# A change to a kernel

A Trainium2 kernel in Tile for eight cores. Each change is traced through the code before it is run; then its result is given, and at the end why.

## The inputs

From the reference program:

~~~python
D_MODEL = 1024
BATCH = 1
SEQ = 1024
DEPTH = 1
CHUNK = 64
NORM_EPS = 1e-6
MIX_WIDTH = D_MODEL
POOL_WIDTH = MIX_WIDTH // 2
POOL_WINDOWS = (2, 4, 8, 16)
POOL_GROUPS = len(POOL_WINDOWS)
POOL_GROUP_DIM = POOL_WIDTH // POOL_GROUPS
GDN_HEAD_DIM = 128
GDN_WIDTH = MIX_WIDTH - POOL_WIDTH
GDN_HEADS = GDN_WIDTH // GDN_HEAD_DIM
CONV_WIDTH = 4
SPLIT_POINTS = (POOL_WIDTH, POOL_WIDTH + GDN_WIDTH, POOL_WIDTH + 2 * GDN_WIDTH, POOL_WIDTH + 3 * GDN_WIDTH, POOL_WIDTH + 4 * GDN_WIDTH, POOL_WIDTH + 4 * GDN_WIDTH + GDN_HEADS)
IN_PROJ_COLS = POOL_WIDTH + 4 * GDN_WIDTH + 2 * GDN_HEADS
PEER_HEADS = 8
PEER_N_KEYS = 128
PEER_N_EXPERTS = PEER_N_KEYS * PEER_N_KEYS
PEER_QUERY_DIM = 256
PEER_HALF = PEER_QUERY_DIM // 2
PEER_TOPK = 16
PEER_TOKEN_BLOCK = 128
kernel_name = "hybrid_pool_gdn_peer_block"
~~~

The reference program's inputs, by name, type and shape, before any split over the cores:

~~~text
x: bfloat16 [1, 1024, 1024]
norm_mix_gain: bfloat16 [1, 1024]
w_in: bfloat16 [1, 1024, 2568]
conv_w: bfloat16 [1, 4, 1536]
a_log: bfloat16 [1, 4]
dt_bias: bfloat16 [1, 4]
gdn_out_gain: bfloat16 [1, 128]
w_pool: bfloat16 [1, 4, 128, 128]
b_pool: bfloat16 [1, 4, 128]
pool_scale: bfloat16 [1, 512]
w_out: bfloat16 [1, 1024, 1024]
norm_ffn_gain: bfloat16 [1, 1024]
peer_w_query: bfloat16 [1, 1024, 2048]
peer_sub_keys_1: bfloat16 [1, 8, 128, 128]
peer_sub_keys_2: bfloat16 [1, 8, 128, 128]
peer_expert_u: bfloat16 [1, 16384, 1024]
peer_expert_v: bfloat16 [1, 16384, 1024]
norm_final_gain: bfloat16 [1024]
~~~

## The kernel

This version passes the check below. Parts that the changes do not touch are left out, as marked.

~~~python
import numpy as np
import concourse.bass as bass
from concourse import mybir
F32 = mybir.dt.float32
F32R = mybir.dt.float32r
BF = mybir.dt.bfloat16
I32 = mybir.dt.int32
A = mybir.AluOpType
AF = mybir.ActivationFunctionType
AX = mybir.AxisListType
GRP = [list(range(8))]
P = 128
EPS = 1e-6
BIG = 1.0e9
WINS = (2, 4, 8, 16)
NC_CAND = 50
def input_shard_spec():
    sh = ("core_a", "core_b", "hbm")
    return {"peer_expert_u": (None, sh, None), "peer_expert_v": (None, sh, None)}
def _tailconsts():
    p = np.arange(P)
    pad = np.zeros((P, 136), np.float32)
    pad[p, 8 + 8 * (p % 16)] = 1.0
    blk = (p[:, None] // 8 == p[None, :] // 8).astype(np.float32)
    sel = (p[:, None] == p[None, :] % 8).astype(np.float32)
    return np.concatenate([pad, blk, sel], axis=1)
def _percore():
    out = np.zeros((8, 65), np.float32)
    for r in range(8):
        pos = r * P + np.arange(16)
        for g, w in enumerate(WINS):
            out[r, g * 16:(g + 1) * 16] = 1.0 / np.minimum(pos + 1, w)
        out[r, 64] = 0.0 if r == 0 else 1.0
    return out
def kernel(tc, ins, outs):
    nc = tc.nc
    V, S, PE, G, SY = nc.vector, nc.scalar, nc.tensor, nc.gpsimd, nc.sync
# ... lines 38 to 45 left out
    def psA(name="pa"):
        return ps.tile([P, 512], F32, name=name, tag="A", bufs=2)
    def psB(name="pb"):
        return ps.tile([P, 1024], BF, name=name, tag="BU", bufs=2)
    def psU(name="pu"):
        return ps.tile([P, 1024], BF, name=name, tag="BU", bufs=2)
    def psC(name="pc"):
        return ps.tile([P, 512], F32, name=name, tag="C", bufs=2)
    def psF(name="pf"):
        return ps.tile([P, 512], F32, name=name, tag="F", bufs=2)
    xr = pp.tile([P, 1024], BF, name="xr")
    front = tc.sbuf_pool(name="front", bufs=1)
    fp = front.__enter__()
    xh = fp.tile([16, 1024], BF, name="xh", tag="wideb", bufs=1)
    prm = fp.tile([56, P], BF, name="prm")
    prm2 = fp.tile([8, P], BF, name="prm2")
    pct = fp.tile([P, 4, 16], F32, name="pct")
    mask = fp.tile([16, 1], F32, name="mask")
    gvec = fp.tile([P, 8], BF, name="gvec")
    ogain = fp.tile([P, P], BF, name="ogain")
    w_ba = fp.tile([P, 8, 8], BF, name="w_ba")
    S.preload_act_table_set("natural_log_exp_and_others")
    SY.dma_start(out=xr[:], in_=x2[bass.ds(pid * P, P), :])
    SY.dma_start(out=xh[:], in_=x2[bass.ds(((pid + 7) % 8) * P + 112, 16), :])
    S.dma_start(out=prm[48:56, :], in_=ins["norm_mix_gain"][0].rearrange("(k c) -> k c", c=P))
    S.dma_start(out=mask[:], in_=pc_d[bass.ds(pid, 1), 64:65].rearrange("o f -> (o f)").partition_broadcast(16))
    S.dma_start(out=prm[0:48, :], in_=ins["conv_w"][0].rearrange("j (t c) -> (j t) c", c=P))
    iof = fp.tile([P, P], F32, name="iof", tag="rdgt", bufs=2)
# ... lines 74 to 80 left out
    def wslot(name):
        return pp.tile([P, 8, 512], BF, name=name, tag="wslot", bufs=6)
    def uaslot(name):
        return pp.tile([P, 4, 1024], BF, name=name, tag="ua", bufs=5)
    def agbuf(name):
        return pp.tile([P, 8, 1024], BF, name=name, tag="ag", bufs=1)
    wk, wv, wq, wp_, wz = (wslot(n) for n in ("w_k", "w_v", "w_q", "w_p", "w_z"))
    un = []
    def load_un(n, gate=None):
        for e in range(len(un), len(un) + n):
            t = fp.tile([P, 1024], BF, name="un", tag="un", bufs=NUN)
            if gate is not None:
                G.tensor_copy(t[0:1, 0:1], gate)
            SY.dma_start(out=t[:], in_=ins["peer_expert_u"][0, e * P:(e + 1) * P, :])
            un.append(t)
    def load_w(t, c0, parts=1):
        if parts == 2:
            for i in range(2):
                if i == 1:
                    SY.dma_start(out=w_ba[:], in_=w_in[:, 2560:2568].rearrange("(k p) c -> p k c", p=P))
                SY.dma_start(out=t[:, :, i * 256:(i + 1) * 256], in_=w_in[:, c0 + i * 256:c0 + (i + 1) * 256].rearrange("(k p) c -> p k c", p=P))
            return
        SY.dma_start(out=t[:], in_=w_in[:, c0:c0 + 512].rearrange("(k p) c -> p k c", p=P))
    wout = []
    def load_wout(i, gate=None):
        t = wslot("wout")
        tv_ = t[:].rearrange("p a b -> p (a b)").rearrange("p (k c) -> p k c", k=4)
        if gate is not None:
            G.tensor_copy(tv_[0:1, 0, 0:1], gate)
        SY.dma_start(out=tv_, in_=ins["w_out"][0, i * 512:(i + 1) * 512, :].rearrange("(k p) c -> p k c", p=P))
        wout.append(tv_)
    wqry = []
    def load_wqry(i, gate=None):
        t = wslot("wqry")
        if gate is not None:
            G.tensor_copy(t[0:1, 0, 0:1], gate)
        SY.dma_start(out=t[:], in_=ins["peer_w_query"][0, :, i * 512:(i + 1) * 512].rearrange("(k p) c -> p k c", p=P))
        wqry.append(t)
    NUN = 8
    load_w(wk, 1024, 2)
# ... lines 121 to 124 left out
    wpool = fp.tile([P, 4, P], BF, name="wpool")
    SY.dma_start(out=wpool[:], in_=ins["w_pool"][0].rearrange("g c d -> c g d"))
    load_wout(0)
    load_un(4)
    gffn = pp.tile([P, 1024], BF, name="gffn")
    SY.dma_start(out=gffn[:], in_=ins["norm_ffn_gain"][0].partition_broadcast(P))
    NT = 144
    ENG = mybir.EngineType
    man = tc.manual_schedule(engines={ENG.PE, ENG.DVE, ENG.Activation})
    man.__enter__()
    ident = pp.tile([P, P], BF, name="ident")
    V.tensor_scalar(out=ident[:], in0=iof[:], scalar1=0.0, scalar2=None, op0=A.is_equal)
    ident_f = fp.tile([P, P], F32, name="ident_f")
    V.tensor_scalar(out=ident_f[:], in0=iof[:], scalar1=0.0, scalar2=None, op0=A.is_equal)
    tri_f = fp.tile([P, P], F32, name="tri_f")
    V.tensor_scalar(out=tri_f[:], in0=iof[:], scalar1=0.0, scalar2=None, op0=A.is_ge)
    maskL = fp.tile([P, P], BF, name="maskL", tag="msk", bufs=1)
    V.tensor_scalar(out=maskL[:], in0=iof[:], scalar1=0.0, scalar2=BIG, op0=A.is_ge, op1=A.mult)
    maskU = fp.tile([P, P], BF, name="maskU")
    V.tensor_scalar(out=maskU[:], in0=iof[:], scalar1=0.0, scalar2=-BIG, op0=A.is_lt, op1=A.mult)
    ones = fp.tile([P, P], F32, name="ones")
    V.memset(ones[:], 1.0)
    nhalf = pp.tile([P, 8], F32, name="nhalf")
    V.memset(nhalf[:], -0.5)
    epsc = pp.tile([P, 1], F32, name="epsc")
    V.memset(epsc[:], EPS)
    onec = pp.tile([P, 1], F32, name="onec")
    V.memset(onec[:], 1.0)
    def rsq(dst, src, n, eps, eng=G):
        eng.tensor_scalar(out=dst, in0=src, scalar1=eps, scalar2=None, op0=A.add)
        G.tensor_tensor(out=dst, in0=dst, in1=nhalf[:, 0:n], op=A.pow)
    def rsq_act(dst, src):
        S.activation(out=dst, in_=src, func=AF.Ln, bias=epsc[0:dst.shape[0], :])
        S.activation(out=dst, in_=dst, func=AF.Exp, scale=-0.5)
    def spin(n):
        sp = psF("spin")
        for _ in range(n):
            PE.matmul(sp[:].rearrange("p (a b) -> p a b", a=4), lhsT=ident[:], rhs=ident[:].unsqueeze(1).to_broadcast([P, 4, P]), start=True, stop=True)
    spin(5)
    sqj = fp.tile([P, 1024], BF, name="sqj", tag="fv", bufs=1)
    rcol = fp.tile([P, 1], F32, name="rcol")
    rhal = fp.tile([16, 1], F32, name="rhal")
    V.tensor_scalar(out=xh[:], in0=xh[:], scalar1=mask[:], scalar2=None, op0=A.mult)
    S.activation(out=sqj[:], in_=xr[:], func=AF.Square, scale=1.0 / 32, accum_out=rcol[:])
    rsq_act(rcol[:], rcol[:])
    S.activation(out=sqj[0:16, :], in_=xh[:], func=AF.Square, scale=1.0 / 32, accum_out=rhal[:])
    rsq_act(rhal[:], rhal[:])
    prmT_ps = ps.tile([P, 1024], BF, name="prmtp", tag="F", bufs=2)
    PE.transpose(prmT_ps[:, 0:56], prm[:], ident[0:56, 0:56])
    prmT = fp.tile([P, 56], F32, name="prmT")
    V.tensor_copy(prmT[:], prmT_ps[:, 0:56])
    def convw(j, t):
        return prmT[:, j * 12 + t:j * 12 + t + 1]
    diag = fp.tile([P, 12, 4, P], BF, name="diag")
    def mkdiag(t0, eng, n=4):
        for t in range(t0, t0 + n):
            for j in range(4):
                if eng is S:
                    S.activation(out=diag[:, t, j, :], in_=ident[:], func=AF.Copy, scale=convw(j, t))
                else:
                    eng.tensor_scalar(out=diag[:, t, j, :], in0=ident[:], scalar1=convw(j, t), scalar2=None, op0=A.mult)
    mkdiag(7, G, 1)
    mkdiag(6, G, 1)
    xT = fp.tile([P, 8, NT], BF, name="xT")
# ... lines 189 to 199 left out
    rdg = fp.tile([P, NT], F32, name="rdg", tag="rdgt", bufs=2)
    V.tensor_scalar(out=rdg[:, 0:P], in0=ident_f[:], scalar1=rcol[:], scalar2=None, op0=A.mult)
    V.tensor_scalar(out=rdg[0:16, P:NT], in0=ident_f[0:16, 0:16], scalar1=rhal[:], scalar2=None, op0=A.mult)
    rbc = fp.tile([P, NT], F32, name="rbc")
    raw = fp.tile([P, 12, 132], BF, name="raw")
    def proj_tile(w, c, acc, i):
        for k in range(8):
            PE.matmul(acc[:, i * 132:(i + 1) * 132], lhsT=w[:, k, c * P:(c + 1) * P], rhs=xT[:, k, 12:NT], start=(k == 0), stop=(k == 7))
    def proj_evac(t0, b2, acc):
        V.tensor_tensor(out=raw[:, t0 + b2 * 2:t0 + b2 * 2 + 2, :], in0=acc[:, 0:264].rearrange("p (a t) -> p a t", a=2),
                        in1=rbc[:, 12:NT].unsqueeze(1).to_broadcast([P, 2, 132]), op=A.mult)
    def conv_mm(cps, t0, cs):
        for c in cs:
            for j in range(4):
                PE.matmul(cps[:, c * P:(c + 1) * P], lhsT=raw[:, t0 + c, 1 + j:1 + j + P], rhs=diag[:, t0 + c, j, :], start=(j == 0), stop=(j == 3))
    silu = {}
    def silu_tanh(nm, cps):
        th_ = fp.tile([P, 4, P], F32, name="th_" + nm, tag="fth", bufs=1)
        s_ = fp.tile([P, 4, P], BF, name="s_" + nm)
        cv = cps[:].rearrange("p (h d) -> p h d", h=4)
        S.activation(out=th_[:], in_=cv, func=AF.Tanh, scale=0.5)
        silu[nm] = s_
        return lambda: V.scalar_tensor_tensor(out=s_[:], in0=th_[:], scalar=1.0, in1=cv, op0=A.add, op1=A.mult)
    def silu_evac(nm, cps):
        silu_tanh(nm, cps)()
    def bc(t, n=4):
        return t.unsqueeze(2).to_broadcast([P, n, P])
    def mm4(out_ps, lhs, rhs, start=True, stop=True):
        for h in range(4):
            PE.matmul(out_ps[:, h * P:(h + 1) * P], lhsT=lhs[:, h, :], rhs=rhs[:, h, :], start=start, stop=stop)
    def v4(t):
        return t[:].rearrange("p (h d) -> p h d", h=4)
    def sscale(dst, src, cols):
        for h in range(4):
            S.activation(out=dst[:, h, :], in_=src[:, h, :], func=AF.Copy, scale=cols[:, h:h + 1])
    def mask_mm(acc, m):
        PE.matmul(acc[:].rearrange("p (a b) -> p a b", a=4), lhsT=ident[:], rhs=m[:].unsqueeze(1).to_broadcast([P, 4, P]), start=True, stop=False, skip_group_check=True)
    def gcum_mm(acc):
        for h in range(4):
            PE.matmul(acc[:, h * P:(h + 1) * P], lhsT=gbc[:, h, :], rhs=tri_f[:], start=False, stop=True, skip_group_check=True)
    sml = {}
    def small(name, n=4):
        sml[name] = fp.tile([P, n], F32, name=name)
        return sml[name]
# ... lines 244 to 249 left out
    gbc = fp.tile([P, 4, P], F32, name="gbc")
    mkdiag(4, S, 2)
    S.activation(out=ea[:], in_=gvec[:, 0:4], func=AF.Exp)
# ... lines 253 to 269 left out
    S.activation(out=ab8[:], in_=ab8[:], func=AF.Exp, scale=-1.0)
    S.activation(out=ab8[:], in_=ab8[:], func=AF.Ln, bias=onec[:])
# ... lines 272 to 274 left out
    GB = psC("GB")
# ... lines 276 to 291 left out
    DB = fp.tile([P, 4, P], F32, name="DB", tag="fdb", bufs=1)
    DTI = fp.tile([P, 4, P], F32, name="DTI")
    for h in range(4):
        S.activation(out=DB[:, h, :], in_=GB[:, h * P:(h + 1) * P], func=AF.Exp, bias=gcb[:, h:h + 1], scale=-1.0)
# ... lines 296 to 298 left out
    kT = fp.tile([P, 4, P], BF, name="kT")
# ... lines 300 to 303 left out
    sq = fp.tile([P, 4, P], BF, name="sq_", tag="sqb", bufs=1)
# ... lines 305 to 318 left out
        S.activation(out=dst[:], in_=src, func=AF.Exp)
    def nb(name):
        return fp.tile([P, 2, 2, P], BF, name=name, tag=name, bufs=2)
    Ps = [nb("Pm0"), nb("Pm1")]
    XTs = [fp.tile([P, 2, P], BF, name="XT%d" % g, tag="XT%d" % g, bufs=2) for g in range(2)]
# ... lines 324 to 333 left out
    XT = fp.tile([P, 4, P], BF, name="XT")
    uT = [uaslot("uT") for _ in range(4)]
    unext = [0]
    def u_tile(mode, psf=None):
        i = unext[0]
        unext[0] += 1
        dst = uT[i // 4][:, i % 4, :]
        tpu = (psf or psU)()
        for k in range(8):
            PE.transpose(tpu[:, k * P:(k + 1) * P], un[i][:, k * P:(k + 1) * P], ident[:])
        def ev():
            if mode == "S":
                S.copy(dst, tpu[:])
            elif mode == "V":
                V.tensor_copy(dst, tpu[:])
            else:
                V.tensor_copy(dst[:, 0:576], tpu[:, 0:576])
                S.copy(dst[:, 576:1024], tpu[:, 576:1024])
        return ev
    cdI = fp.tile([P, 4, P], BF, name="cdI")
    rw = fp.tile([P, 4, P], BF, name="rw")
    kd = fp.tile([P, 4, P], BF, name="kd")
    vb = fp.tile([P, 4, P], BF, name="vb", tag="bvb", bufs=1)
    ident2 = fp.tile([P, P], BF, name="ident2", tag="msk", bufs=1)
# ... lines 358 to 364 left out
    pT = fp.tile([P, 4, NT], F32, name="pT")
    fl = {}
    def pool_tile(g):
        if g % 2 == 0:
            fl["pp"] = psF("pps")
        acc, i = fl["pp"], g % 2
        for k in range(8):
            PE.matmul(acc[:, i * NT:(i + 1) * NT], lhsT=wp_[:, k, g * P:(g + 1) * P], rhs=xT[:, k, :], start=(k == 0), stop=(k == 7))
    def pool_evac(b2):
        V.tensor_tensor(out=pT[:, b2 * 2:b2 * 2 + 2, :], in0=fl["pp"][:, 0:2 * NT].rearrange("p (a t) -> p a t", a=2),
                        in1=rbc[:].unsqueeze(1).to_broadcast([P, 2, NT]), op=A.mult)
# ... lines 376 to 390 left out
    def apply_mm(g, nP):
        xp = psC("xp")
        old = XTs[g]
        for h in range(2):
            if g == 1:
                PE.matmul(xp[:, h * P:(h + 1) * P], lhsT=ident[:], rhs=old[:, h, :], start=True, stop=False)
            PE.matmul(xp[:, h * P:(h + 1) * P], lhsT=nP[:, 0, h, :], rhs=old[:, h, :], start=(g == 0), stop=True)
        return xp
    def apply_ev(g, xp, last):
        xv = xp[:, 0:256].rearrange("p (h d) -> p h d", h=2)
        old = XTs[g]
        if last:
            dst = XT[:, g * 2:g * 2 + 2, :]
        else:
            XTs[g] = fp.tile([P, 2, P], BF, name="XTn", tag="XT%d" % g, bufs=2)
            dst = XTs[g][:]
        if g == 0:
            V.tensor_tensor(out=dst, in0=xv, in1=old[:], op=A.add)
        else:
            S.copy(dst, xv)
# ... lines 411 to 435 left out
    for lev in range(6):
        last = lev == 5
        cur, nxt, xps = list(Ps), [None, None], []
        for g in range(2):
            if not last:
                nxt[g] = square(g, lev == 4)
            xps.append(apply_mm(g, cur[g]))
        for g in range(2):
            apply_ev(g, xps[g], last)
# ... lines 445 to 447 left out
    wn = fp.tile([P, 4, P], BF, name="wn")
    uu = fp.tile([P, 4, P], BF, name="uu")
    MN = fp.tile([P, 2, 4, P], BF, name="MN")
    def pair(lhs, rhs, dst, tile_fn):
        for g in range(2):
            acc = tile_fn("pair")
            for h in range(2):
                PE.matmul(acc[:, h * P:(h + 1) * P], lhsT=lhs[:, g * 2 + h, :], rhs=rhs[:, g * 2 + h, :], start=True, stop=True)
            (V.tensor_copy if g == 0 else S.copy)(dst[:, g * 2:g * 2 + 2], acc[:, 0:256].rearrange("p (h d) -> p h d", h=2))
# ... lines 457 to 461 left out
        PE.matmul(mps[:, h * P:(h + 1) * P], lhsT=wn[:, h, :], rhs=kd[:, h, :], start=False, stop=True, skip_group_check=True)
    V.tensor_copy(MN[:, 0], v4(mps))
    nps = psC("nps")
    mm4(nps, kd, uu)
    S.copy(MN[:, 1], v4(nps))
    ag1 = agbuf("ag1")
    with tc.collective(replica_groups=GRP, shared_outs=[ag1[:]], sems=1) as cc:
        cc.remote_dma_broadcast_einops(ag1[:], MN[:].rearrange("p a h d -> p (a h d)"), remote_sem=cc.sems[0], repeat="R p f -> S p R f")
        cc.wait_inc(cc.sems[0], 16, acquire=[ag1[:]])
    Sall = uaslot("Sall")[:].rearrange("p a (b h d) -> p (a b) h d", b=2, h=4)
    V.memset(Sall[:, 0], 0.0)
    qa0 = psF("qp")
    proj_tile(wq, 0, qa0, 0)
    proj_tile(wq, 1, qa0, 1)
    proj_evac(0, 0, qa0)
    qa1 = psA("qp")
    proj_tile(wq, 2, qa1, 0)
    proj_tile(wq, 3, qa1, 1)
    proj_evac(0, 1, qa1)
    pool_tile(0)
    pool_tile(1)
    pool_evac(0)
    cq = psF("convq")
    conv_mm(cq, 0, range(4))
    silu_evac("q", cq)
    q4 = silu["q"]
    pool_tile(2)
    pool_tile(3)
    pool_evac(1)
    GB2 = psC("GB2")
    mask_mm(GB2, maskU)
    gcum_mm(GB2)
    p2ps = psU()
    PE.transpose(p2ps[:, 0:8], prm2[:], ident[0:8, 0:8])
    prm2T = fp.tile([P, 8], F32, name="prm2T")
    V.tensor_copy(prm2T[:], p2ps[:, 0:8])
    V.tensor_tensor(out=prm2T[:, 0:4], in0=prm2T[:, 0:4], in1=prm2T[:, 4:8], op=A.mult)
    w1 = fp.tile([P, 4, NT], F32, name="w1")
    w2 = fp.tile([P, 4, NT], F32, name="w2")
    G.tensor_tensor(out=w1[:, :, 1:NT], in0=pT[:, :, 1:NT], in1=pT[:, :, 0:NT - 1], op=A.add)
    G.tensor_tensor(out=w2[:, 1:4, 3:NT], in0=w1[:, 1:4, 3:NT], in1=w1[:, 1:4, 1:NT - 2], op=A.add)
    G.tensor_tensor(out=w1[:, 2:4, 7:NT], in0=w2[:, 2:4, 7:NT], in1=w2[:, 2:4, 3:NT - 4], op=A.add)
    G.tensor_tensor(out=w2[:, 3:4, 15:NT], in0=w1[:, 3:4, 15:NT], in1=w1[:, 3:4, 7:NT - 8], op=A.add)
    qd = fp.tile([P, 4, P], BF, name="qd")
    qT = fp.tile([P, 4, P], BF, name="qT")
    zps = psF("zps")
    def z_mm(k0):
        for k in range(k0, k0 + 4):
            PE.matmul(zps[:], lhsT=xT[:, k, 16:NT], rhs=wz[:, k, :], start=(k == 0), stop=(k == 7))
    tp = psB()
    for h in range(4):
        PE.transpose(tp[:, h * P:(h + 1) * P], q4[:, h, :], ident[:])
    S.copy(qT[:], tp[:, 0:512].rearrange("p (h d) -> p h d", h=4))
    for h in range(4):
        S.activation(out=DTI[:, h, :], in_=GB2[:, h * P:(h + 1) * P], func=AF.Exp, bias=ngc[:, h:h + 1])
    sscale(qd, q4, egc)
    z_mm(0)
    qk = psA("qk")
    mm4(qk, kT, qT)
    z_mm(4)
    qkT = fp.tile([P, 4, P], BF, name="qkT")
    V.tensor_tensor(out=qkT[:], in0=v4(qk), in1=DTI[:], op=A.mult)
    RT = fp.tile([P, 4, P], BF, name="RT")
    dT = fp.tile([P, 4, P], BF, name="dT")
    tmpd = fp.tile([P, 4, 16], F32, name="tmpd")
    def pool_diff(gs):
        for g in gs:
            src = (w1, w2, w1, w2)[g]
            V.tensor_tensor(out=tmpd[:, g, :], in0=src[:, g, 16:32], in1=pct[:, g, :], op=A.mult)
            V.scalar_tensor_tensor(out=dT[:, g, 16:P], in0=src[:, g, 32:NT], scalar=1.0 / WINS[g], in1=pT[:, g, 32:NT], op0=A.mult, op1=A.subtract)
    gz = fp.tile([P, 4, P], F32, name="gz", tag="fdb", bufs=1)
    zr = fp.tile([P, 4, P], F32, name="zr", tag="fv", bufs=1)
    sq2 = fp.tile([P, 4, P], BF, name="sq2", tag="sqb", bufs=1)
    epq = small("epq")
    G.tensor_scalar(out=ogain[:], in0=ogain[:], scalar1=0.5, scalar2=None, op0=A.mult)
    mixT = fp.tile([P, 8, P], BF, name="mixT")
    hps = [psC("hp0"), psC("hp1")]
    g1 = raw[0:1, 2, 0:1]
    load_wout(1, g1)
    load_un(4, g1)
    def load_unl():
        i = len(un) // 4
        t = wslot("unl")[:].rearrange("p a b -> p (a b)").rearrange("p (e d) -> p e d", e=4)
        G.tensor_copy(t[0:1, 0, 0:1], g1)
        SY.dma_start(out=t, in_=ins["peer_expert_u"][0, i * 512:(i + 1) * 512, :].rearrange("(e p) d -> p e d", p=P))
        un.extend(t[:, e, :] for e in range(4))
    load_unl()
    skn = pp.tile([P, 8, 2, P], BF, name="skn")
    for i in range(4):
        load_wqry(i, g1)
        if i == 1:
            SY.dma_start(out=skn[:, :, 0, :], in_=ins["peer_sub_keys_1"][0].rearrange("h k c -> k h c"))
            SY.dma_start(out=skn[:, :, 1, :], in_=ins["peer_sub_keys_2"][0].rearrange("h k c -> k h c"))
    def hp_pre(half):
        for k in range(4):
            PE.matmul(hps[half][:], lhsT=mixT[:, k, :], rhs=wout[0][:, k, half * 512:(half + 1) * 512], start=(k == 0), stop=False, skip_group_check=True)
    def sq2_(h):
        S.activation(out=sq2[:, h, :], in_=q4[:, h, :], func=AF.Square, accum_out=ssq[:, h:h + 1])
    def chain_fill(n):
        if n == 1:
            pool_diff((0, 1))
            for h in range(3):
                sq2_(h)
        elif n == 2:
            rps = psF("rps")
            for h in range(4):
                PE.matmul(rps[:, h * P:(h + 1) * P], lhsT=qd[:, h, :], rhs=ident[:], start=True, stop=False)
                PE.matmul(rps[:, h * P:(h + 1) * P], lhsT=wn[:, h, :], rhs=qkT[:, h, :], start=False, stop=True)
            pool_diff((2, 3))
            V.tensor_tensor(out=dT[:, :, 0:16], in0=tmpd[:], in1=pT[:, :, 16:32], op=A.subtract)
            S.copy(RT[:], v4(rps))
        elif n == 3:
            S.activation(out=zr[:], in_=zps[:].rearrange("p (h d) -> p h d", h=4), func=AF.Copy, scale=rcol[:])
            sq2_(3)
            G.tensor_scalar(out=epq[:], in0=ssq[:], scalar1=P * EPS, scalar2=4.0 * P * EPS * EPS, op0=A.mult, op1=A.add)
            fl["u"] = u_tile("V")
            fl["y"] = psF("yps")
            for g in range(4):
                PE.matmul(fl["y"][:, g * P:(g + 1) * P], lhsT=wpool[:, g, :], rhs=dT[:, g, :], start=True, stop=True)
            fl["u"]()
        elif n == 4:
            fl["u"] = u_tile("V")
            for g in range(4):
                if g < 2:
                    V.tensor_scalar(out=mixT[:, g, :], in0=fl["y"][:, g * P:(g + 1) * P], scalar1=prm2T[:, 4 + g:5 + g], scalar2=prm2T[:, g:g + 1], op0=A.mult, op1=A.add)
                else:
                    S.activation(out=mixT[:, g, :], in_=fl["y"][:, g * P:(g + 1) * P], func=AF.Identity, scale=prm2T[:, 4 + g:5 + g], bias=prm2T[:, g:g + 1])
        elif n == 5:
            S.activation(out=gz[:], in_=zr[:], func=AF.Tanh, scale=0.5)
            S.preload_act_table_set("natural_log_exp_and_others")
            hp_pre(0)
            fl["u"]()
        else:
            hp_pre(1)
    mn = ag1[:].rearrange("p r (a h d) -> p r a h d", a=2, h=4)
    V.tensor_copy(Sall[:, 1], mn[:, 0, 1])
    for n in range(1, 7):
        sps_ = [psA("sp_"), psA("sp_")]
        PE.matmul(sps_[1][:, 0:256], lhsT=ident[:], rhs=mn[:, n, 1, 2:4, :].rearrange("p h d -> p (h d)"), start=True, stop=False, skip_group_check=True)
        for hp in range(2):
            for hh in range(2):
                h = hp * 2 + hh
                PE.matmul(sps_[hp][:, hh * P:(hh + 1) * P], lhsT=mn[:, n, 0, h, :], rhs=Sall[:, n, h, :], start=(hp == 0), stop=True, skip_group_check=True)
        for hp in range(2):
            dst = Sall[:, n + 1, hp * 2:hp * 2 + 2, :]
            src = sps_[hp][:, 0:256].rearrange("p (h d) -> p h d", h=2)
            if hp == 0:
                V.tensor_tensor(out=dst, in0=src, in1=mn[:, n, 1, 0:2, :], op=A.add)
            else:
                (V.tensor_copy if n == 6 else S.copy)(dst, src)
        chain_fill(n)
    Smine = fp.tile([P, 4, P], BF, name="Smine", tag="bvb", bufs=1)
    V.tensor_copy(Smine[:], Sall.rearrange("p n h d -> p n (h d)")[:, bass.ds(pid, 1), :].rearrange("p o (h d) -> p (o h) d", h=4))
    V.scalar_tensor_tensor(out=gz[:], in0=gz[:], scalar=1.0, in1=zr[:], op0=A.add, op1=A.mult)
    G.tensor_tensor(out=gz[:], in0=gz[:], in1=ogain[:].unsqueeze(1).to_broadcast([P, 4, P]), op=A.mult)
    ops = [psA("ops"), psA("ops")]
    osq = fp.tile([P, 4, P], BF, name="osq", tag="sqb", bufs=1)
    rso = fp.tile([P, 4], F32, name="rso")
    ogz = fp.tile([P, 4, P], F32, name="ogz", tag="fth", bufs=1)
    for h in range(4):
        dst = ops[h // 2][:, (h % 2) * P:(h % 2 + 1) * P]
        PE.matmul(dst, lhsT=qkT[:, h, :], rhs=uu[:, h, :], start=True, stop=False)
        PE.matmul(dst, lhsT=RT[:, h, :], rhs=Smine[:, h, :], start=False, stop=True)
    for h in range(2):
        S.activation(out=osq[:, h, :], in_=ops[0][:, h * P:(h + 1) * P], func=AF.Square, scale=float(P) ** -0.5, accum_out=rso[:, h:h + 1])
    V.tensor_copy(ogz[:, 2:4], ops[1][:, 0:256].rearrange("p (h d) -> p h d", h=2))
    for h in range(2, 4):
        V.scalar_tensor_tensor(out=osq[:, h, :], in0=ogz[:, h, :], scalar=1.0 / P, in1=ogz[:, h, :], op0=A.mult, op1=A.mult, accum_out=rso[:, h:h + 1])
    V.tensor_tensor(out=rso[:], in0=rso[:], in1=epq[:], op=A.add)
    S.activation(out=rso[:], in_=rso[:], func=AF.Ln)
    S.activation(out=rso[:], in_=rso[:], func=AF.Exp, scale=-0.5)
    for g in range(2):
        V.tensor_tensor(out=ogz[:, g * 2:g * 2 + 2], in0=ops[g][:, 0:256].rearrange("p (h d) -> p h d", h=2), in1=gz[:, g * 2:g * 2 + 2], op=A.mult)
    u_ev = [u_tile("V"), u_tile("S")]
    og = fp.tile([P, 4, P], BF, name="og")
    for h in range(4):
        if h == 3:
            S.activation(out=og[:, h, :], in_=ogz[:, h, :], func=AF.Copy, scale=rso[:, h:h + 1])
        else:
            V.tensor_scalar(out=og[:, h, :], in0=ogz[:, h, :], scalar1=rso[:, h:h + 1], scalar2=None, op0=A.mult)
    spin(2)
    tps = [ps.tile([P, 1024], BF, name="ogt", tag="F", bufs=2) for _ in range(2)]
    for h in range(4):
        PE.transpose(tps[h // 2][:, (h % 2) * P:(h % 2 + 1) * P], og[:, h, :], ident[:])
    V.tensor_copy(mixT[:, 4:6, :], tps[0][:, 0:256].rearrange("p (h d) -> p h d", h=2))
    S.copy(mixT[:, 6:8, :], tps[1][:, 0:256].rearrange("p (h d) -> p h d", h=2))
    for ev in u_ev:
        ev()
    hres = pp.tile([P, 1024], F32, name="hres")
    hsq = fp.tile([P, 1024], BF, name="hsq", tag="wideb", bufs=1)
    hg = [fp.tile([P, 512], F32, name="hg0", tag="fdb", bufs=1), fp.tile([P, 512], F32, name="hg1", tag="fv", bufs=1)]
    rh2 = fp.tile([P, 4], F32, name="rh2")
    for i, (c0, c1) in enumerate(((0, 512), (512, 768), (768, 1024))):
        half, o0 = (0, 0) if i == 0 else (1, c0 - 512)
        acc = hps[half][:, o0:o0 + c1 - c0]
        for k in range(4):
            PE.matmul(acc, lhsT=mixT[:, 4 + k, :], rhs=wout[1][:, k, c0:c1], start=False, stop=(k == 3), skip_group_check=True)
    for i, (c0, c1) in enumerate(((0, 512), (512, 768), (768, 1024))):
        half, o0 = (0, 0) if i == 0 else (1, c0 - 512)
        V.tensor_tensor(out=hres[:, c0:c1], in0=hps[half][:, o0:o0 + c1 - c0], in1=xr[:, c0:c1], op=A.add)
        if i < 2:
            S.activation(out=hsq[:, c0:c1], in_=hres[:, c0:c1], func=AF.Square, scale=1.0 / 32, accum_out=rh2[:, i:i + 1])
        else:
            V.scalar_tensor_tensor(out=hsq[:, c0:c1], in0=hres[:, c0:c1], scalar=1.0 / 1024, in1=hres[:, c0:c1], op0=A.mult, op1=A.mult, accum_out=rh2[:, 2:3])
    for half in range(2):
        G.tensor_tensor(out=hg[half][:], in0=hres[:, half * 512:(half + 1) * 512], in1=gffn[:, half * 512:(half + 1) * 512], op=A.mult)
    V.tensor_scalar(out=rh2[:, 3:4], in0=rh2[:, 0:1], scalar1=rh2[:, 1:2], scalar2=EPS, op0=A.add, op1=A.add)
    rh = fp.tile([P, 1], F32, name="rh")
    S.activation(out=rh[:], in_=rh2[:, 2:3], func=AF.Ln, bias=rh2[:, 3:4])
    S.activation(out=rh[:], in_=rh[:], func=AF.Exp, scale=-0.5)
    def psFb():
        return ps.tile([P, 1024], BF, name="puf", tag="A", bufs=2)
    u_ev = [u_tile("V"), u_tile("S"), u_tile("V", psFb), u_tile("S", psFb)]
    hfb = fp.tile([P, 1024], BF, name="hfb")
    hfT = pp.tile([P, 8, P], BF, name="hfT")
    V.tensor_scalar(out=hfb[:, 0:512], in0=hg[0][:], scalar1=rh[:], scalar2=None, op0=A.mult)
    V.tensor_scalar(out=hfb[:, 512:640], in0=hg[1][:, 0:128], scalar1=rh[:], scalar2=None, op0=A.mult)
    S.activation(out=hfb[:, 640:1024], in_=hg[1][:, 128:512], func=AF.Copy, scale=rh[:])
    for half in range(2):
        tp = ps.tile([P, 1024], BF, name="hft", tag="F", bufs=2)
        for k in range(4):
            PE.transpose(tp[:, k * P:(k + 1) * P], hfb[:, half * 512 + k * P:half * 512 + (k + 1) * P], ident[:])
        dst = hfT[:, half * 4:half * 4 + 4, :]
        (V.tensor_copy if half == 0 else S.copy)(dst, tp[:, 0:512].rearrange("p (k t) -> p k t", k=4))
    for ev in u_ev:
        ev()
    assert unext[0] == 8
    man.__exit__(None, None, None)
    front.__exit__(None, None, None)
    psp.__exit__(None, None, None)
    psq = tc.psum_pool(name="ps2", bufs=1, reuse_waits="tile")
    ps2 = psq.__enter__()
    def pbA(name="pa"):
        return ps2.tile([P, 512], F32, name=name, tag="A", bufs=3)
    def pbB(name="pb"):
        return ps2.tile([P, 1024], BF, name=name, tag="B", bufs=1)
    def pbC(name="pc"):
        return ps2.tile([P, 512], F32, name=name, tag="C", bufs=2)
    def pbY(name="py"):
        return ps2.tile([P, P], F32, name=name, tag="Y", bufs=2)
    back = tc.sbuf_pool(name="back", bufs=1, reuse_waits="tile")
    bp = back.__enter__()
    ag2 = agbuf("ag2")
    with tc.collective(replica_groups=GRP, shared_outs=[ag2[:]], sems=1) as cc:
        cc.remote_dma_broadcast_einops(ag2[:], hfT[:].rearrange("p k t -> p (k t)"), remote_sem=cc.sems[0], repeat="R p f -> S p R f")
        cc.wait_inc(cc.sems[0], 16, acquire=[ag2[:]])
    hT = ag2[:].rearrange("p r (k t) -> p r k t", k=8)
    g1 = ag2[0:1, 0, 0:1]
    load_unl()
    hd = nc.dram_tensor("hres_d", [P, 1024], F32)
    for j in range(8):
        SY.dma_start(out=hd[j * 16:(j + 1) * 16, :], in_=hres[j::8, :])
    vw = []
    for i in range(4):
        t = wslot("vw")
        G.tensor_copy(t[0:1, 0, 0:1], ag2[0:1, 0, 0:1])
        SY.dma_start(out=t[:].rearrange("p a b -> p (a b)").rearrange("p (e d) -> p e d", e=4), in_=ins["peer_expert_v"][0, i * 512:(i + 1) * 512, :].rearrange("(e p) d -> p e d", p=P))
        vw.append(t[:].rearrange("p a b -> p (a b)").rearrange("p (e d) -> p e d", e=4))
    ict = bp.tile([P, 912], I32, name="ict", tag="t4", bufs=1)
    lane = ict[:, 0:512]
    code = ict[:, 512:912]
    G.iota(lane, pattern=[[0, 4], [1, P]], base=0, channel_multiplier=0)
    off = 0
    codev = code.rearrange("p (h c) -> p h c", h=8)
    for a in range(8):
        n = 16 // (a + 1)
        G.iota(codev[:, :, off:off + n], pattern=[[0, 8], [1, n]], base=a * 16, channel_multiplier=0)
        off += n
    G.iota(codev[:, :, off:off + 8], pattern=[[0, 8], [16, 8]], base=128, channel_multiplier=0)
    iota16 = bp.tile([P, 16], BF, name="iota16")
    G.iota(iota16[:], pattern=[[1, 16]], base=0, channel_multiplier=0, allow_small_or_imprecise_dtypes=True)
    iotar = bp.tile([P, P, 16], BF, name="iotar")
    G.iota(iotar[:], pattern=[[1, P], [0, 16]], base=0, channel_multiplier=0, allow_small_or_imprecise_dtypes=True)
    skT = bp.tile([P, 16, P], F32R, name="skT", tag="w8", bufs=2)
    sc = bp.tile([P, 16, P], F32, name="sc", tag="w8", bufs=2)
    def sub_keys(b8):
        tp = pbB()
        for i in range(8):
            r = b8 * 8 + i
            PE.transpose(tp[:, i * P:(i + 1) * P], skn[:, r // 2, r % 2, :], ident[:])
        V.tensor_copy(skT[:, b8 * 8:(b8 + 1) * 8, :], tp[:].rearrange("p (k t) -> p k t", k=8))
    def queries(b4):
        acc = pbC("qps")
        for i in range(4):
            for k in range(8):
                PE.matmul(acc[:, i * P:(i + 1) * P], lhsT=wqry[b4][:, k, i * P:(i + 1) * P], rhs=hfT[:, k, :], start=(k == 0), stop=(k == 7))
        qTs = bp.tile([P, 4, P], F32R, name="qTs", tag="qTs", bufs=2)
        S.copy(qTs[:], acc[:].rearrange("p (a t) -> p a t", a=4))
        return qTs
    def scores(b4, qTs):
        sps = pbA("sps")
        for i in range(4):
            r = b4 * 4 + i
            PE.matmul(sps[:, i * P:(i + 1) * P], lhsT=qTs[:, i, :], rhs=skT[:, r, :], start=True, stop=True)
        V.scalar_tensor_tensor(out=sc[:, b4 * 4:b4 * 4 + 4, :].rearrange("p a k -> p (a k)").bitcast(I32), in0=sps[:].bitcast(I32),
                               scalar=-128, in1=lane, op0=A.bitwise_and, op1=A.bitwise_or)
    tcst_d = nc.inline_tensor(_tailconsts(), name="tail_tab")
    tcst = bp.tile([P, 392], F32, name="tcst")
    G.tensor_copy(tcst[0:1, 0:1], ag2[0:1, 0, 0:1])
    SY.dma_start(out=tcst[:], in_=tcst_d[:, :])
    blk8 = tcst[:, 136:264]
    pad8 = bp.tile([P, 136], BF, name="pad8")
    G.tensor_copy(pad8[:], tcst[:, 0:136])
    gf8 = bp.tile([8, P], BF, name="gf8")
    SY.dma_start(out=gf8[:], in_=ins["norm_final_gain"][:].rearrange("(c d) -> c d", c=8))
    gf8f = bp.tile([8, P], F32, name="gf8f")
    G.tensor_copy(gf8f[:], gf8[:])
    gfin = bp.tile([P, P], F32, name="gfin")
    hpc = bp.tile([P, 8, P], F32, name="hpc", tag="t4", bufs=1)
    SY.dma_start(out=hpc[:], in_=hd[:, :].rearrange("(j a) (c d) -> (a c) j d", a=16, c=8))
    act = []
    def unit(u):
        eg, e, half = u // 8, (u // 2) % 4, u % 2
        if u % 8 == 0:
            act.append(uaslot("act"))
        acc = pbA("act")
        for k in range(8):
            PE.matmul(acc[:].rearrange("p (r t) -> p r t", r=4), lhsT=uT[eg][:, e, k * P:(k + 1) * P], rhs=hT[:, half * 4:half * 4 + 4, k, :], start=(k == 0), stop=(k == 7))
        S.activation(out=act[eg][:, e, half * 512:(half + 1) * 512].rearrange("p (r j a) -> p r a j", r=4, j=8), in_=acc[:].rearrange("p (r a j) -> p r a j", r=4, j=8), func=AF.Gelu)
    grx = []
    def onehots(j):
        t0 = j * 16
        oa = bp.tile([P, P, 16], BF, name="oa", tag="oa", bufs=2)
        ob = bp.tile([P, P, 16], BF, name="ob", tag="ob", bufs=2)
        def bcT(s):
            return selT[:, s, t0:t0 + 16].unsqueeze(1).to_broadcast([P, P, 16])
        V.tensor_tensor(out=oa[:], in0=iotar[:], in1=bcT(0), op=A.is_equal)
        V.tensor_tensor(out=ob[:], in0=iotar[:], in1=bcT(1), op=A.is_equal)
        V.tensor_tensor(out=ob[:], in0=ob[:], in1=bcT(2), op=A.mult)
        gs = bp.tile([P, P, 16], BF, name="gs", tag="gs", bufs=2)
        return oa, ob, gs
    def gate_mm(oh, q4):
        oa, ob, gs = oh
        gp = pbC("gp")
        for tt in range(4):
            t = q4 * 4 + tt
            PE.matmul(gp[:, tt * P:(tt + 1) * P], lhsT=ob[:, :, t], rhs=oa[:, :, t], start=True, stop=True)
        S.copy(gs[:, :, q4 * 4:q4 * 4 + 4].rearrange("p i t -> p t i"), gp[:].rearrange("p (t i) -> p t i", t=4))
    def gate_send(j, oh):
        gs = oh[2]
        if j < 4:
            gr = bp.tile([P, 8, 16, 16], BF, name="gr", tag="gr", bufs=4)[:]
        else:
            if j % 2 == 0:
                grx.append(wslot("grx"))
            gr = grx[-1][:].rearrange("p a b -> p (a b)")[:, (j % 2) * 2048:(j % 2 + 1) * 2048].rearrange("p (r e t) -> p r e t", r=8, e=16)
        with tc.collective(replica_groups=GRP, shared_outs=[gr], sems=1, stream="g") as cc:
            cc.remote_dma_broadcast_einops(gr.rearrange("p r e t -> p r (e t)"), gs[:].rearrange("p (s e) t -> p s (e t)", s=8), remote_sem=cc.sems[0], rearrange="R p S f -> S p R f")
            cc.wait_inc(cc.sems[0], 16, acquire=[gr])
        return gr
    with tc.manual_schedule(engines={ENG.PE, ENG.DVE, ENG.Activation}):
        v16 = bp.tile([P, 16, 16], F32, name="v16")
        def top16(rows):
            for r0 in range(rows.start, rows.stop, 2):
                for r in (r0, r0 + 1):
                    V.max(out=v16[:, r, 0:8], in_=sc[:, r, :])
                for r in (r0, r0 + 1):
                    V.match_replace(out=sc[:, r, :], in_to_replace=v16[:, r, 0:8], in_values=sc[:, r, :], imm_value=-3.0e38)
                for r in (r0, r0 + 1):
                    V.max(out=v16[:, r, 8:16], in_=sc[:, r, :])
        qs = [queries(0)]
        sub_keys(0)
        qs.append(queries(1))
        sub_keys(1)
        scores(0, qs[0])
        top16(range(0, 4))
        u_tile("S", pbB)()
        qs.append(queries(2))
        scores(1, qs[1])
        top16(range(4, 8))
        u_tile("S", pbB)()
        qs.append(queries(3))
        scores(2, qs[2])
        top16(range(8, 12))
        u_tile("S", pbB)()
        unit(0)
        scores(3, qs[3])
        top16(range(12, 16))
        for u in range(1, 5):
            unit(u)
            if u == 2:
                u_tile("S", pbB)()
        v16v = v16[:].rearrange("p (h s) a -> p h s a", s=2)
        ii = bp.tile([P, 16, 16], I32, name="ii")
        V.tensor_scalar(out=ii[:].rearrange("p a b -> p (a b)"), in0=v16[:].rearrange("p a b -> p (a b)").bitcast(I32), scalar1=127, scalar2=None, op0=A.bitwise_and)
        ib = bp.tile([P, 16, 16], BF, name="ib")
        V.tensor_copy(ib[:], ii[:])
        ibv = ib[:].rearrange("p (h s) a -> p h s a", s=2)
        cand = bp.tile([P, 8, NC_CAND], F32, name="cand")
        off = 0
        for a in range(8):
            n = 16 // (a + 1)
            V.tensor_tensor(out=cand[:, :, off:off + n], in0=v16v[:, :, 1, 0:n], in1=v16v[:, :, 0, a:a + 1].to_broadcast([P, 8, n]), op=A.add)
            off += n
        V.tensor_tensor(out=cand[:, :, off:off + 8], in0=v16v[:, :, 0, 8:16], in1=v16v[:, :, 1, 0:1].to_broadcast([P, 8, 8]), op=A.add)
        cf = cand[:].rearrange("p h c -> p (h c)").bitcast(I32)
        V.scalar_tensor_tensor(out=cf, in0=cf, scalar=-256, in1=code, op0=A.bitwise_and, op1=A.bitwise_or)
        t16 = bp.tile([P, 8, 16], F32, name="t16")
        for h0 in range(0, 8, 4):
            for h in range(h0, h0 + 4):
                V.max(out=t16[:, h, 0:8], in_=cand[:, h, :])
            for h in range(h0, h0 + 4):
                V.match_replace(out=cand[:, h, :], in_to_replace=t16[:, h, 0:8], in_values=cand[:, h, :], imm_value=-3.0e38)
            for h in range(h0, h0 + 4):
                V.max(out=t16[:, h, 8:16], in_=cand[:, h, :])
        dx = bp.tile([P, 8, 16], F32, name="dx")
        V.tensor_tensor(out=dx[:], in0=t16[:], in1=t16[:, :, 0:1].to_broadcast([P, 8, 16]), op=A.subtract)
        th = bp.tile([P, 8, 16], F32, name="th")
        S.activation(out=th[:], in_=dx[:], func=AF.Tanh, scale=0.5)
        num = bp.tile([P, 8, 16], F32, name="num")
        V.tensor_scalar(out=num[:], in0=th[:], scalar1=-1.0, scalar2=1.0, op0=A.mult, op1=A.add)
        V.reciprocal(num[:], num[:])
        V.scalar_tensor_tensor(out=num[:], in0=th[:], scalar=1.0, in1=num[:], op0=A.add, op1=A.mult)
        zs = bp.tile([P, 8], F32, name="zs")
        V.reduce_sum(out=zs[:], in_=num[:], axis=AX.X)
        V.reciprocal(zs[:], zs[:])
        sel = bp.tile([P, 3, 8, 16], BF, name="sel")
        V.tensor_tensor(out=sel[:, 2], in0=num[:], in1=zs[:].unsqueeze(2).to_broadcast([P, 8, 16]), op=A.mult)
        for u in range(5, 13):
            unit(u)
        gfp = pbY("gfp")
        PE.matmul(gfp[:, 0:P], lhsT=tcst[0:8, 264:392], rhs=gf8f[:], start=True, stop=True)
        S.copy(gfin, gfp[:, 0:P])
        tb = t16[:].rearrange("p h k -> p (h k)").bitcast(I32)
        abi = bp.tile([P, 2, P], I32, name="abi")
        V.tensor_scalar(out=abi[:, 0, :], in0=tb, scalar1=4, scalar2=15, op0=A.logical_shift_right, op1=A.bitwise_and)
        V.tensor_scalar(out=abi[:, 1, :], in0=tb, scalar1=15, scalar2=None, op0=A.bitwise_and)
        abb = bp.tile([P, 2, 8, 16], BF, name="abb")
        V.tensor_copy(abb[:].rearrange("p s h k -> p s (h k)"), abi[:])
        for s in range(2):
            for hh in range(2):
                h0 = hh * 4
                eq = bp.tile([P, 4, 16, 16], BF, name="eq", tag="eq", bufs=2)
                V.tensor_tensor(out=eq[:], in0=abb[:, s, h0:h0 + 4].unsqueeze(3).to_broadcast([P, 4, 16, 16]),
                                in1=iota16[:].unsqueeze(1).unsqueeze(1).to_broadcast([P, 4, 16, 16]), op=A.is_equal)
                V.tensor_tensor(out=eq[:], in0=eq[:], in1=ibv[:, h0:h0 + 4, s, :].unsqueeze(2).to_broadcast([P, 4, 16, 16]), op=A.mult)
                with nc.allow_low_precision("integers up to 127 are exact"):
                    V.tensor_reduce(out=sel[:, s, h0:h0 + 4], in_=eq[:], axis=AX.X, op=A.add)
        tp = pbB("selT")
        for s in range(3):
            PE.transpose(tp[:, s * P:(s + 1) * P], sel[:, s].rearrange("p h k -> p (h k)"), ident[:])
        selT = bp.tile([P, 3, P], BF, name="selT")
        for s in range(3):
            V.tensor_copy(selT[:, s, :].rearrange("p (j a) -> p a j", j=8), tp[:, s * P:(s + 1) * P].rearrange("p (a j) -> p a j", j=8))
        unit(13)
        unit(14)
        grs, oh = [], onehots(0)
        for j in range(8):
            nxt = onehots(j + 1) if j < 7 else None
            unit(15 + 2 * j)
            if j < 4:
                u_tile("S", pbB)()
            gate_mm(oh, 0)
            gate_mm(oh, 1)
            unit(16 + 2 * j)
            gate_mm(oh, 2)
            gate_mm(oh, 3)
            grs.append(gate_send(j, oh))
            oh = nxt
        unit(31)
        S.preload_act_table_set("natural_log_exp_and_others")
    with tc.manual_schedule(engines={ENG.PE, ENG.DVE, ENG.Activation, ENG.Pool}):
        outv = outs[0][0].rearrange("(p j) d -> j p d", j=8)
        tail = agbuf("tail")
        wjs = {}
        def make_w(j):
            wj = bp.tile([P, 16, P], BF, name="wj", tag="w8", bufs=2)
            for eg in range(4):
                V.tensor_tensor(out=wj[:, eg * 4:eg * 4 + 4, :].rearrange("p e (r t) -> p e r t", r=8),
                                in0=act[eg][:].rearrange("p e (r t) -> p e r t", r=8)[:, :, :, j * 16:j * 16 + 16],
                                in1=grs[j][:, :, eg * 4:eg * 4 + 4, :].rearrange("p r e t -> p e r t"), op=A.mult)
            wjs[j] = wj
        ys, ysl = {}, []
        def reduce1(j):
            y = bp.tile([P, P], F32, name="y", tag="y", bufs=2)
            if j < 7:
                V.tensor_tensor(out=y[:], in0=tail[:, 2 + j % 2, 0:P], in1=hpc[:, j, :], op=A.add)
            else:
                for c in range(4, 8):
                    PE.matmul(ysl[0][:, 0:P], lhsT=pad8[:, 8 - c:136 - c], rhs=tail[:, 6, c * P:(c + 1) * P], start=False, stop=(c == 7))
                V.tensor_tensor(out=y[:], in0=ysl[0][:, 0:P], in1=hpc[:, j, :], op=A.add)
            ysq = bp.tile([P, P], BF, name="ysq", tag="ysq", bufs=2)
            yss = bp.tile([P, 2], F32, name="yss", tag="yss", bufs=2)
            V.scalar_tensor_tensor(out=ysq[:], in0=y[:], scalar=1.0 / 1024, in1=y[:], op0=A.mult, op1=A.mult, accum_out=yss[:, 0:1])
            ys[j] = (y, yss)
        def reduce2(j):
            y, yss = ys[j]
            yms = pbY("yms")
            PE.matmul(yms[:, 0:1], lhsT=blk8, rhs=yss[:, 0:1], start=True, stop=True)
            rsq_act(yss[:, 1:2], yms[:, 0:1])
            yo = bp.tile([P, P], BF, name="yo", tag="yo", bufs=2)
            V.scalar_tensor_tensor(out=yo[:], in0=y[:], scalar=yss[:, 1:2], in1=gfin[:], op0=A.mult, op1=A.mult)
            fin = tail[:, 4 + j % 2, :]
            with tc.collective(replica_groups=GRP, shared_outs=[fin], sems=1, stream="f") as cc:
                cc.remote_dma_broadcast_einops(fin, yo[:], remote_sem=cc.sems[0], repeat="R (a c) f -> S (R a) (c f)", sizes={"a": 16, "c": 8})
                cc.wait_inc(cc.sems[0], 16, acquire=[fin])
            SY.dma_start(out=outv[j], in_=fin)
        make_w(0)
        for j in range(8):
            if j < 7:
                make_w(j + 1)
            part = tail[:, j % 2, :]
            pieces = [(0, 512), (512, 1024)] if j < 7 else [(0, 512), (512, 768), (768, 1024)]
            for pi, (c0, c1) in enumerate(pieces):
                acc = pbA("vps")
                for e in range(16):
                    PE.matmul(acc[:, 0:c1 - c0], lhsT=wjs[j][:, e, :], rhs=vw[e // 4][:, e % 4, c0:c1], start=(e == 0), stop=(e == 15))
                    if j > 0 and pi == 1 and e == 1:
                        reduce1(j - 1)
                    if j > 0 and pi == 1 and e == 7:
                        reduce2(j - 1)
                    if pi == 2 and e == 7:
                        ysl.append(pbY("ysum"))
                        for c in range(4):
                            PE.matmul(ysl[0][:, 0:P], lhsT=pad8[:, 8 - c:136 - c], rhs=tail[:, 6, c * P:(c + 1) * P], start=(c == 0), stop=False)
# ... lines 977 to 994 left out
~~~

## The check

Each version is built for the chip and then run in the instruction-level simulator with its race detector on. The run must end, and the outputs must be finite and agree with the reference within bounds. A version can fail by a data race, a semaphore race, a deadlock, NaN or inf, wrong values, a read of memory that it has not written, or a refusal by the build. The simulator fills memory that was never written with NaN and refuses most reads of bytes that still belong to an earlier tile. Tile gives a tile its slot at its first write; tiles of one tag take their slots in the order in which the code first writes them, while other ready work may be reordered; a deadlock over slots is found when the kernel is built. The race detector takes semaphore waits and drains, with what follows from them, as order. Queue order serves between TensorE's matmuls and transposes, except in the row-tile case below; on another engine it does not order a compute instruction's write after an earlier compute instruction's read, whatever the distance. It also counts as data races, when nothing orders them, two engines on one PSUM bank and 32-partition quadrant, reads included; two matmuls from different row tiles of one tiling mode into one bank and quadrant; and two Pool instructions in which different Q7 cores both read or both write the same 16 partitions, the cores being counted from each operand's start partition. A wait on an engine's compute instruction covers its earlier compute instructions. Most reads of SBUF or PSUM bytes last written under another tensor's name are refused, padding included.

## Change 1, to the kernel above

~~~diff
--- before.py
+++ after.py
@@ -545,9 +545,8 @@
         G.tensor_copy(t[0:1, 0, 0:1], g1)
         SY.dma_start(out=t, in_=ins["peer_expert_u"][0, i * 512:(i + 1) * 512, :].rearrange("(e p) d -> p e d", p=P))
         un.extend(t[:, e, :] for e in range(4))
-    load_unl()
     skn = pp.tile([P, 8, 2, P], BF, name="skn")
-    for i in range(4):
+    for i in range(3):
         load_wqry(i, g1)
         if i == 1:
             SY.dma_start(out=skn[:, :, 0, :], in_=ins["peer_sub_keys_1"][0].rearrange("h k c -> k h c"))
@@ -705,12 +704,12 @@
     with tc.collective(replica_groups=GRP, shared_outs=[ag2[:]], sems=1) as cc:
         cc.remote_dma_broadcast_einops(ag2[:], hfT[:].rearrange("p k t -> p (k t)"), remote_sem=cc.sems[0], repeat="R p f -> S p R f")
         cc.wait_inc(cc.sems[0], 16, acquire=[ag2[:]])
+    load_wqry(3, uT[1][0:1, 3, 576:577])
     hT = ag2[:].rearrange("p r (k t) -> p r k t", k=8)
     g1 = ag2[0:1, 0, 0:1]
     load_unl()
+    load_unl()
     hd = nc.dram_tensor("hres_d", [P, 1024], F32)
-    for j in range(8):
-        SY.dma_start(out=hd[j * 16:(j + 1) * 16, :], in_=hres[j::8, :])
     vw = []
     for i in range(4):
         t = wslot("vw")
@@ -767,8 +766,6 @@
     gf8f = bp.tile([8, P], F32, name="gf8f")
     G.tensor_copy(gf8f[:], gf8[:])
     gfin = bp.tile([P, P], F32, name="gfin")
-    hpc = bp.tile([P, 8, P], F32, name="hpc", tag="t4", bufs=1)
-    SY.dma_start(out=hpc[:], in_=hd[:, :].rearrange("(j a) (c d) -> (a c) j d", a=16, c=8))
     act = []
     def unit(u):
         eg, e, half = u // 8, (u // 2) % 4, u % 2
@@ -825,22 +822,21 @@
         sub_keys(1)
         scores(0, qs[0])
         top16(range(0, 4))
-        u_tile("S", pbB)()
         qs.append(queries(2))
         scores(1, qs[1])
         top16(range(4, 8))
-        u_tile("S", pbB)()
-        qs.append(queries(3))
+        unit(0)
         scores(2, qs[2])
         top16(range(8, 12))
-        u_tile("S", pbB)()
-        unit(0)
+        unit(1)
+        for j in range(8):
+            S.dma_start(out=hd[j * 16:(j + 1) * 16, :], in_=hres[j::8, :])
+        qs.append(queries(3))
+        unit(2)
         scores(3, qs[3])
         top16(range(12, 16))
-        for u in range(1, 5):
+        for u in range(3, 5):
             unit(u)
-            if u == 2:
-                u_tile("S", pbB)()
         v16v = v16[:].rearrange("p (h s) a -> p h s a", s=2)
         ii = bp.tile([P, 16, 16], I32, name="ii")
         V.tensor_scalar(out=ii[:].rearrange("p a b -> p (a b)"), in0=v16[:].rearrange("p a b -> p (a b)").bitcast(I32), scalar1=127, scalar2=None, op0=A.bitwise_and)
@@ -879,9 +875,13 @@
         V.tensor_tensor(out=sel[:, 2], in0=num[:], in1=zs[:].unsqueeze(2).to_broadcast([P, 8, 16]), op=A.mult)
         for u in range(5, 13):
             unit(u)
+            if u >= 9:
+                u_tile("S", pbB)()
         gfp = pbY("gfp")
         PE.matmul(gfp[:, 0:P], lhsT=tcst[0:8, 264:392], rhs=gf8f[:], start=True, stop=True)
         S.copy(gfin, gfp[:, 0:P])
+        hpc = bp.tile([P, 8, P], F32, name="hpc", tag="t4", bufs=1)
+        SY.dma_start(out=hpc[:], in_=hd[:, :].rearrange("(j a) (c d) -> (a c) j d", a=16, c=8))
         tb = t16[:].rearrange("p h k -> p (h k)").bitcast(I32)
         abi = bp.tile([P, 2, P], I32, name="abi")
         V.tensor_scalar(out=abi[:, 0, :], in0=tb, scalar1=4, scalar2=15, op0=A.logical_shift_right, op1=A.bitwise_and)
~~~

### Trace

1. The hunks in order.
 - Front: one `load_unl()` goes, and the `load_wqry` loop runs 3 times, not 4 (tag "wslot", 6 slots; list `un`).
 - After the ag2 collective: `load_wqry(3, uT[1][0:1, 3, 576:577])` and a second `load_unl()` come in. The eight SY stores to `hd` go.
 - The `hpc` tile and its load leave the early place (tag "t4", 1 slot).
 - Scores section: `unit(0..2)` move between scores, three `u_tile` calls go, `queries(3)` moves later, and eight `S.dma_start` stores to `hd` come in. The loop becomes 3..4 and loses its `u_tile`.
 - In units 5..12, `u_tile` follows `u >= 9`.
 - `hpc` and its load now follow `gfin`.

2. Indices of `un`. The front makes 4 with `load_un(4)` and 4 with `load_un(4, g1)`. Then `i = len(un) // 4` gives 2 for the first late `load_unl()` and 3 for the second: rows 1024..1535 and 1536..2047. These are the rows of experts 8..11 and 12..15, as before. The closure takes `g1` from the enclosing function at call time, and `g1 = ag2[0:1, 0, 0:1]` stands before both calls. The list reaches 16 entries.

3. Indices of `uT`. `assert unext[0] == 8` still holds, as front calls are untouched. `u >= 9` holds for 9, 10, 11 and 12, giving `u_tile` 8..11, all of `uT[2]`. Then `j < 4` gives 12..15, all of `uT[3]`. `unit(u)` reads `uT[u // 8]`. Units 0..7 read `uT[0]`, units 8..15 `uT[1]`, both complete in the front. Unit 16 runs in trip j = 0, after tile 11; unit 24 runs in trip j = 4, after tile 15 in trip 3. Nothing is read before it is written.

4. The new gate. `uT[1][:, 3, :]` is tile 7, the fourth of `u_ev`, with mode "S": `S.copy(dst, tpu[:])` writes all 1024 columns, so column 576 has data. `G.tensor_copy` moves one BF element within SBUF, legal on Pool. The cross-engine read is tracked through tile access history, and the following DMA overwrites the gate cell with a tracked order. `wqry.append` makes it entry 3, which `queries(3)` reads.

5. Slots of "ua" (5). First writes now run: `Sall`, `uT[0]`, `uT[1]`, act0 (unit 0), act1 (unit 8), `uT[2]` (after unit 9), `uT[3]` (trip 0), act2 (unit 16), act3 (unit 24). The sixth needs one release: `Sall` ended with the `Smine` copy. The seventh takes `uT[0]`, last read by unit 7. The eighth takes `uT[1]`, last read by unit 15, which precedes unit 16 on TensorE. The ninth takes `uT[2]`, last read by unit 23, ahead of unit 24. Each release lies earlier in program order, so no cycle forms here.

6. Slots of "wslot" (6). The first six are wk, wv, wq, wp, wz and wout0, which all end in the front. Then wout1, wqry0, wqry1, wqry2, wqry3 take five slots as the projections finish. The first late unl can take the sixth, after `hp_pre`; the next unl takes wout1's, after the output matmuls. The vw tiles then need the four wqry slots, released by `queries(0)` to `queries(3)`. The grx tiles, first written at j = 4 and j = 6, need the two unl slots: the first ends at tile 11, the second at tile 15 in trip 3. The counts work.

7. Does a Pool wait for vw3 block something that `queries(3)` needs? The vw3 gate copy waits for `queries(3)`. On TensorE that call now lies behind `scores(2)` and `unit(1)`. Tag "A" has 3 banks: sps0, sps1, unit 0, and then sps2 needs one of them released; the evacuations of sps0, sps1 and sps2 read `lane`, written by `G.iota` after the vw copies in source order. Were Pool held to source order, vw3 would wait for `queries(3)`, that for `unit(1)`, and that, with sps0, sps1 and sps2 holding the 3 banks, for the iota behind vw3. The vw copies and the iota, however, stand outside the manual regions: after `man.__exit__` and before the `with` whose list is `{ENG.PE, ENG.DVE, ENG.Activation}`. The iota into `ict` has no dependency on vw and its slot is the first of "t4", so it is ready work and may go ahead of a gate copy without a slot. That leaves a residual doubt about priorities, not a forced cycle.

8. PSUM and score tiles. After sps2 the order in tag "A" is unit 1, unit 2, sps3. Each needs one bank that an earlier tile of the tag has released. The evacuations are on VectorE or ScalarE in matching order. `qTs` has 2 slots: `queries(3)` needs `scores(1)` done, and it is. Tag "C" gets its third and fourth qps after two ScalarE copies. Tag "B" has one slot, and each `u_tile` is evacuated at once by `S.copy`. Row tiles do not differ.

9. Is `unit(0)` too early for ag2? `hT` is a view of `ag2`, and `wait_inc(cc.sems[0], 16, acquire=[ag2[:]])` precedes it. The send needs `hfT` only, and nothing in it waits for units or scores on another core. TensorE only stalls.

10. The `hd` stores. ScalarE's queue issues HWDGE DMAs from `hres`, finished in the front, to DRAM, same shapes and dtype as before. The Trainium skill says that a DMA reading what another wrote must wait for its completion semaphore, whichever queue it is on. The old pair also needed such a wait, although both ends were on SY, because a queue alone does not order a DMA's read after an earlier DMA's write. Here `hd` is the same traced tensor and Tile generates the waits from access history across engines. All eight stores precede the load in trace order, covering rows 0..127, so no row is unwritten.

11. The `hpc` slot. Its 4096 bytes set the size of "t4" as before, against 3648 for `ict`. The last reads of `ict` are `lane` in `scores(3)` and `code` in the `cf` instruction, both earlier in VectorE order than anything needing `hpc`, first read in `reduce1(0)`. SY waits for the release and no engine there waits for SY in return.

12. Weighing. Values and indices agree in steps 2 to 4, and slots in steps 5, 6 and 11. The riskiest new access is the `hd` read by SY after ACT's stores, closed by tracked dependencies on `hd`. The riskiest resource is the vw3 and `lane` relation of step 7, closed by the gate copy and the iota standing outside the manual regions. Lines left out (the rest of the front) are not touched by the diff. The forecast is a pass, with a deadlock as the leading alternative.

Verdict before the run: it passes the check (chance of passing: 83 in 100).

### Result

The version passed the check.

## Why change 1 passed

A near version deadlocked:

~~~text
concourse.bass_interp.DeadlockException: Deadlock detected!
Tile hpc_1226 (needed by I-1227, InstDMACopy from kernel.py::770) is waiting for a slot of tag 't4' of pool 'back' (bufs=1); all of that tag's slots are held by ict_1199.
If the tiles on a line above must be live at the same time, raise bufs= for their tag or give some of them another tag.
Core 0, ins I-1431, InstDMACopy from kernel.py::835 deadlocked waiting for instruction I-1227, InstDMACopy from kernel.py::770 to complete in instruction I-1431
Core 0, ins I-1432, InstDMACopy from kernel.py::835 deadlocked waiting for instruction I-1227, InstDMACopy from kernel.py::770 to complete in instruction I-1432
[cut]
~~~

From that version to this one:

~~~diff
--- before.py
+++ after.py
@@ -767,6 +767,4 @@
     G.tensor_copy(gf8f[:], gf8[:])
     gfin = bp.tile([P, P], F32, name="gfin")
-    hpc = bp.tile([P, 8, P], F32, name="hpc", tag="t4", bufs=1)
-    SY.dma_start(out=hpc[:], in_=hd[:, :].rearrange("(j a) (c d) -> (a c) j d", a=16, c=8))
     act = []
     def unit(u):
@@ -883,4 +881,6 @@
         PE.matmul(gfp[:, 0:P], lhsT=tcst[0:8, 264:392], rhs=gf8f[:], start=True, stop=True)
         S.copy(gfin, gfp[:, 0:P])
+        hpc = bp.tile([P, 8, P], F32, name="hpc", tag="t4", bufs=1)
+        SY.dma_start(out=hpc[:], in_=hd[:, :].rearrange("(j a) (c d) -> (a c) j d", a=16, c=8))
         tb = t16[:].rearrange("p h k -> p (h k)").bitcast(I32)
         abi = bp.tile([P, 2, P], I32, name="abi")
~~~

The easiest place to break was the order between the eight `S.dma_start(out=hd[...], in_=hres[j::8, :])` stores and the load into `hpc` that reads `hd`. Tile orders the two by their order in the code. Here the load stands after `S.copy(gfin, gfp[:, 0:P])`, so it waits for the stores. It also waits for the only "t4" slot, freed once `ict` is read by `scores(3)` and by the `cf` instruction. Nothing before that release needs `hpc`.

The near version differs only in having that load earlier, above `act = []`. There the stores follow the read, so they are writes after a read. The message says `hpc_1226` waits for the slot held by `ict_1199`, and that I-1431 and I-1432 wait for I-1227; counted from the hunk headers, line 835 of the near version is the `S.dma_start` store, so these are two of the eight. In the manual ScalarE order the stores precede the `S.copy` in `queries(3)`. Without that copy `scores(3)` cannot run, so `ict` is never released: a cycle.

The original kernel had the load early too. Its stores were on SY, ahead of the load in the code and outside the manual list, so they did not wait for it. That tracking rule comes from Tile's access history; the cycle comes from the code and the message.

On a chip. No chip run of this version is shown, and a pass in the simulator leaves that open.

The trace in hindsight. The forecast was right. Step 10 decided it: "All eight stores precede the load in trace order". It used that only for unwritten rows; step 11 adds the slot release, and together they rule the cycle out, though the trace never spelled out that the reverse order deadlocks. Step 9's "The send needs `hfT` only" is false: `agbuf` has `tag="ag", bufs=1`, so `ag2` also needs `ag1`'s slot, which the state chain has finished with by then. Step 7 rested on assumed freedom of the Pool order; source order would have deadlocked by that step's own chain, so the pass shows that the `lane` iota was not held behind the vw3 gate copy. Step 12's "the rest of the front" is false: lines 977 to 994, also left out, end the tail, though the diff does not touch them either. The counts in steps 2 to 6, 8 and 11 recount correctly.

To carry over. When DRAM stores move into a manually ordered queue, check that the load reading them still follows them in the code. If it comes first, the stores wait for it, and its slot must not be held by a tile whose last reader depends on work queued behind those stores.
